# A change to a kernel

A Trainium2 kernel in raw Bass. Each change is traced through the code before it is run; then its result is given, and at the end why.

## The inputs

From the reference program:

~~~python
D_MODEL = 1024
BATCH = 1
SEQ = 256
DEPTH = 1
ATTN_HEADS = 8
HEAD_DIM = D_MODEL // 16
ATTN_WIDTH = ATTN_HEADS * HEAD_DIM
ROPE_DIM = HEAD_DIM // 4
ROPE_THETA = 500000.0
MOBA_BLOCK = 256
MOBA_TOP_K = 3
QUERY_CHUNK = 64
POOL_WINDOWS = (2, 4, 8, 16)
POOL_GROUPS = len(POOL_WINDOWS)
POOL_WIDTH = D_MODEL // 2
POOL_GROUP_DIM = POOL_WIDTH // POOL_GROUPS
N_BRANCHES = 2
IN_WIDTH = 3 * ATTN_WIDTH + POOL_WIDTH + N_BRANCHES * D_MODEL
D_FF = 2816
CONV_WIDTH = 3
EPS = 1e-6
NEG_INF = -1e30
MIX_WIDTH = D_MODEL
CONV_CH = MIX_WIDTH // 2
RWKV_CH = MIX_WIDTH - CONV_CH
RWKV_HEAD = 64
RWKV_HEADS = RWKV_CH // RWKV_HEAD
CONV_WIDTH_2 = 31
LORA_W = 64
LORA_A = 64
LORA_G = 128
RWKV_PROJ = 3 * RWKV_CH + LORA_W + LORA_A + LORA_G
IN_PROJ = 2 * CONV_CH + RWKV_PROJ
RWKV_SPLITS = [RWKV_CH, 2 * RWKV_CH, 3 * RWKV_CH, 3 * RWKV_CH + LORA_W, 3 * RWKV_CH + LORA_W + LORA_A]
PEER_HEADS = 8
PEER_NKEYS = 128
PEER_EXPERTS = PEER_NKEYS * PEER_NKEYS
PEER_DQ = 256
def setup_inputs(seed=0):
    out = dict(first_inputs(seed))
    for name, value in second_inputs(seed + 1).items():
        if name != "x":
            out[name + "_2"] = value
    return out
def setup_inputs(seed=0):
    import zlib
    import numpy as np
    out = dict(_drawn_inputs(seed))
    spreads = {}
    factors = {'norm_mix_g': 4.576,
     'b_gate': 2.944,
     'q_norm_g': 8.0,
     'k_norm_g': 8.0,
     'norm_ffn_g': 3.805,
     'conv_b': 3.99,
     'ada_b_2': 3.942,
     'norm_mix_g_2': 7.234,
     'conv_dw_b_2': 64.0,
     'conv_ln_w_2': 64.0,
     'conv_ln_b_2': 64.0,
     'rwkv_w2_2': 35.688,
     'rwkv_a0_2': 5.326,
     'rwkv_k_k_2': 41.128,
     'rwkv_k_a_2': 5.36,
     'rwkv_gn_w_2': 64.0,
     'rwkv_gn_b_2': 64.0,
     'norm_ffn_g_2': 64.0,
     'final_g_2': 8.066,
     'conv_dw_w_2': 4.813,
     'rwkv_w0_2': 7.643,
     'peer_w_q_2': 8.0,
     'peer_sub_keys_2': 8.0,
     'peer_u_2': 8.0,
     'peer_v_2': 8.0}
    for name, (base, spread) in spreads.items():
        noise = np.random.default_rng([zlib.crc32(name.encode()), seed]).standard_normal(out[name].shape)
        drawn = base * np.exp(spread * noise) if base else spread * noise
        out[name] = __import__('jax').numpy.asarray(drawn.astype(out[name].dtype))
    for name, factor in factors.items():
        out[name] = (out[name] * factor).astype(out[name].dtype)
    return out
~~~

## The kernel

This version passes the check below. Parts that the changes do not touch are left out, as marked.

~~~python
from contextlib import ExitStack
import concourse.bass as bass
from concourse import mybir
F32 = mybir.dt.float32
F32R = mybir.dt.float32r
U32 = mybir.dt.uint32
ACT = mybir.ActivationFunctionType
ALU = mybir.AluOpType
AX = mybir.AxisListType.X
P = 128
TOK = 256
D = 1024
KT = D // P
CHUNK = 1024
RING = 4
AHEAD = 3
# ... lines 17 to 19 left out
NKEY = 128
# ... lines 21 to 28 left out
W_Q = W_OUT2 + KT
EXP_U = W_Q + 2048 // P
EXP_V = EXP_U + NKEY
CHUNKS = EXP_V + NKEY
assert W_OUT2 % RING == 0
# ... lines 34 to 36 left out
assert ADA == ADA_EARLY + 32
# ... lines 38 to 41 left out
VECTORS = [
# ... lines 43 to 47 left out
    ("norm_ffn_g_2", 8), ("final_g_2", 8), ("eps", 3),
]
COL = {}
_at = 0
for _name, _n in VECTORS:
    COL[_name] = _at
    _at += _n
NVEC = _at
# ... lines 56 to 85 left out
def count_products():
# ... lines 87 to 92 left out
                if entry[3] == "act":
                    act += 1
                else:
                    dve += 1
            evicted.append((dve, act))
# ... lines 98 to 103 stand in the diff
    def mark(self, ins):
        ins.then_inc(self.sem, 1)
        self.n += 1
    def wait(self):
        self.eng.wait_ge(self.sem, self.n if self.i is None else self.i * self.per + self.n)
# ... lines 109 to 113 left out
    def leave(self, count):
        assert self.n - self.n0 == self.per, (self.n - self.n0, self.per)
        self.n = self.n0 + self.per * count
        self.i = None
def build(nc, ins, out):
    with ExitStack() as ctx:
        def sb(name, shape, dt=F32):
            return ctx.enter_context(nc.sbuf_tensor(name, shape, dt))
        sems = {}
        def sem(name):
            if name not in sems:
                sems[name] = ctx.enter_context(nc.semaphore(name))
            return sems[name]
        bank = [ctx.enter_context(nc.psum_tensor(f"bank{b}", [P, 512], F32)) for b in range(8)]
# ... lines 128 to 135 stand in the diff
        vec = sb("vec", [P, NVEC])
        mod = sb("mod", [P, ADA])
        gain = sb("gain", [P, KT])
        gain2 = sb("gain2", [P, 4])
        csil = sb("csil", [P, KT])
        pick = sb("pick", [P, 2])
        warm = sb("warm", [P, 1])
        kept = sb("kept", [P, KEPT])
        arena = sb("arena", [P, 32768])
        i0T = sb("i0T", [P, TOK])
        def V(name, n=1, at=0):
            return vec[:, COL[name] + at:COL[name] + at + n]
# ... lines 148 to 153 left out
        class Arena:
            def __init__(self, at, end=32768):
                self.at, self.end = at, end
            def __call__(self, n):
                a = self.at
                self.at += n
                assert self.at <= self.end, (self.at, self.end)
                return arena[:, a:a + n]
        def column(name, at, each, i):
            at += COL[name]
            return vec[:, at:at + 1] if isinstance(i, int) else vec[:, bass.ds(i * each + at, 1)]
# ... lines 165 to 192 left out
        assert A.at <= ada_at
# ... lines 194 to 206 left out
        xT, packed, consts, lora, wpool_d, keys_d = (ins[k] for k in ("xT", "vec", "consts", "lora", "w_pool", "keys"))
# ... lines 208 to 238 left out
        HALF = [slice(0, 64), slice(64, 128)]
# ... lines 240 to 280 left out
        DENSE_AT = 60
# ... lines 282 to 289 left out
        def h_group(b, i, lo):
            each = (TOP_FIRST if lo else NKEY - TOP_FIRST) * 4
            at = (0 if lo else SPLIT) + b * each
            flat = arena[:, at:at + each] if isinstance(i, int) else arena[:, bass.ds(i * 2 * each + at, each)]
            return flat.rearrange("p (e t) -> p e t", t=4)
        def by_four(ap):
# ... lines 296 to 301 stand in the diff
        x_flat = xres[:].rearrange("p a b -> p (a b)")
        spill = ins["spill"]
        S = sem
        landed = [S(f"landed{s}") for s in range(RING)]
        hi_ready, lo_ready, chunk_used = S("hi_ready"), S("lo_ready"), S("chunk_used")
# ... lines 307 to 309 left out
        def _(sp):
            def load(b, src, n, i=0, per=RING):
                if b >= RING:
                    sp.wait_ge(lo_ready, b - RING + 1 + per * i)
# ... lines 314 to 318 left out
            def load_all(b, src, n0, count):
                assert count % RING == 0
                with sp.Fori(0, count // RING) as i:
# ... lines 322 to 367 left out
            load_all(EXP_U, ins["u"], 0, NKEY)
            load_all(EXP_V, ins["v"], 0, NKEY)
# ... lines 370 to 373 left out
        def _(act):
            own = Chain(act, S("act_step"))
            def split(b, i=0, per=RING):
                if b >= CHUNKS:
                    return
                s = b % RING
                act.wait_ge(landed[s], 16 * (b // RING + 1) + 16 * (per // RING) * i)
                if b >= RING:
                    act.wait_ge(chunk_used, b - RING + 1 + per * i)
                act.activation(w_hi[:, s], raw[:, s], ACT.Copy).then_inc(hi_ready, 1)
            def splits(b, count):
                assert count % RING == 0
                with act.Fori(0, count // RING) as i:
# ... lines 387 to 392 left out
            def norm(n, shift=None):
# ... lines 394 to 396 left out
                for k in range(KT):
                    act.wait_ge(S("norm_y"), KT * n + k + 1)
                    if shift is None:
                        act.activation(x_hi[:, k], y_[:, k], ACT.Copy).then_inc(S("norm_hi"), 1)
                    else:
                        act.activation(x_hi[:, k], y_[:, k], ACT.Identity, bias=shift[:, k:k + 1])\
                           .then_inc(S("norm_hi"), 1)
            act.dma_start(vec[:, :], packed).then_inc(S("vec_landed"), 16)
# ... lines 405 to 418 left out
            for k in range(KT):
                act.activation(c_wide[:, k], ones[:, 0:32], ACT.Copy, scale=csil[:, k:k + 1]).then_inc(S("c_wide"), 1)
            def taken(b, dst, i=0, func=ACT.Copy, **kw):
                act.wait_ge(chunk_used, b + 1 + 4 * i)
# ... lines 423 to 432 left out
            def turned(h):
# ... lines 434 to 437 left out
                act.activation(pT[:, b], bank[2 + b][:, 0:384], ACT.Copy).then_inc(S("pT"), 1)
            def pool_taken(half):
                act.wait_ge(S("pool_mixed"), half + 1)
                for g in (2 * half, 2 * half + 1):
                    act.activation(pool_out[:, g], bank[6][:, (g % 2) * TOK:(g % 2) * TOK + TOK], ACT.Copy,
                                   scale=V("pool_scale", 1, g)).then_inc(S("pool_out"), 1)
            for j in range(32):
                split(j + AHEAD)
                act.wait_ge(chunk_used, j + 1)
                src = bank[j % 2][:, 0:TOK]
                if j < 12:
                    m = act.activation(qkv[:, j], src, ACT.Copy)
                elif j < 16:
                    if j == 12:
                        act.wait_ge(S("pads_zero"), 1)
                    m = act.activation(upool[:, j - 12, 16:272], src, ACT.Copy)
# ... lines 454 to 462 left out
                if j == 13:
                    for t in range(2):
                        act.wait_ge(S("v_turned"), t + 1)
                        act.activation(v_tok[:, t], bank[6 + t][:, :], ACT.Copy).then_inc(S("v_tok"), 1)
# ... lines 467 to 472 left out
                if j == 25:
                    act.wait_ge(S("head_out"), 4)
                    act.activation(f_hi[:, :], bank[4][:, 0:TOK], ACT.Copy).then_inc(S("branch_hi"), 1)
# ... lines 476 to 478 left out
            for f in range(1, 4):
                act.wait_ge(S("head_out"), HEADS)
                act.activation(x_hi[:, f], bank[4 + f // 2][:, (f % 2) * TOK:(f % 2) * TOK + TOK], ACT.Copy)\
# ... lines 482 to 485 left out
            for g in range(4):
                act.activation(x_hi[:, 4 + g], pool_out[:, g], ACT.Copy).then_inc(S("branch_hi"), 1)
# ... lines 488 to 494 left out
            for k in range(KT):
                act.wait_ge(S("mixed"), k // 2 + 1)
                if k == 0:
                    act.wait_ge(chunk_used, BRANCH + 8)
                act.activation(x_hi[:, k], mixed[:, k], ACT.Copy).then_inc(S("mixed_hi"), 1)
# ... lines 500 to 506 left out
            def ffn_step(q, i=0):
                b = FFN + 3 * q - 1 if q else FFN
                for h in range(2):
                    split(b + h + AHEAD, i, 12)
                    act.wait_ge(chunk_used, b + h + 1 + 12 * i)
# ... lines 512 to 514 left out
                    act.activation(upad[:, h, 2:258], bank[h][:, 0:TOK], ACT.Copy)
# ... lines 516 to 524 left out
                if q:
                    act.wait_ge(chunk_used, b + 3 + 12 * i)
                act.activation(f_hi[:, :], fa, ACT.Copy).then_inc(S("ffn_hi"), 1)
# ... lines 528 to 538 left out
            def mix_taken(n, dst, func=ACT.Copy, **kw):
                split(MIX + n + AHEAD)
                act.wait_ge(chunk_used, MIX + n + 1)
# ... lines 542 to 555 left out
            for f in range(4):
                half = slice((f % 2) * TOK, (f % 2) * TOK + TOK)
                act.activation(sw[:, f], bank[2 + f // 2][:, half], ACT.Sigmoid, bias=V("rwkv_w0_2", 1, f)).then_inc(S("decay"), 1)
            for f in range(4):
                half = slice((f % 2) * TOK, (f % 2) * TOK + TOK)
# ... lines 561 to 563 left out
            for f in range(2):
                act.activation(gg[:, 2 * f:2 * f + 2].rearrange("p a b -> p (a b)"), bank[6 + f][:, :], ACT.Copy).then_inc(S("g_out"), 1)
# ... lines 566 to 583 left out
            def token_major(n):
                act.wait_ge(S("turned"), n + 1)
                dst = (zt, bt, kt_, vt)[n // 2]
                act.activation(dst[:, n % 2], bank[(2, 3, 6, 7)[n % 4]][:, :], ACT.Copy).then_inc(S("tok_major"), 1)
            def tap_pair(m):
# ... lines 589 to 591 left out
                for f in (2 * g, 2 * g + 1):
                    ins_ = act.activation(tap_product[:, 2 * (m % 3) + f % 2], cy[:, f, tap:tap + 256], ACT.Copy,
# ... lines 594 to 606 left out
            for s, step in enumerate(NEUMANN):
                for b in range(4):
                    for k, (lhs, rhs, dst, how) in enumerate(step):
# ... lines 610 to 612 left out
                        act.activation(MAT[dst][:, b].rearrange("p a b -> p (a b)"), neu_bank(s, b, k), ACT.Copy)\
# ... lines 614 to 617 left out
            for c in range(2):
                act.wait_ge(S("m1T_prod"), c + 1)
                act.activation(m1T.rearrange("p f (t c s) -> p c t f s", t=2, c=2)[:, c], bank[2 + c][:, :].rearrange("p (t f s) -> p t f s", t=2, f=4),
                               ACT.Copy).then_inc(S("m1T"), 1)
# ... lines 622 to 624 left out
            for t in range(2):
                act.wait_ge(S("m2_prod"), t + 1)
                act.activation(m2[:, t], bank[t][:, :], ACT.Copy).then_inc(S("m2"), 1)
# ... lines 628 to 635 left out
            for f in range(2):
                act.wait_ge(S("y_prod"), 2)
                act.activation(yy.rearrange("p f (t c s) -> p c f t s", t=2, c=2)[:, f], bank[4 * f][:, :].rearrange("p (f t s) -> p f t s", f=4, t=2),
                               ACT.Copy).then_inc(S("y_out"), 1)
# ... lines 640 to 645 left out
            for f in range(4):
                act.wait_ge(S("conv_silu"), f + 1)
                act.activation(x_hi[:, f], co[:, f], ACT.Copy).then_inc(S("mixed_hi"), 1)
            act.wait_ge(S("y_var"), 1)
            act.activation(y_rstd, bank[4][:, 0:16], ACT.Sqrt, bias=V("eps", 1, 1), scale=1.0 / 64).then_inc(S("y_std"), 1)
            for f in range(4):
                act.wait_ge(S("y_done"), f // 2 + 1)
                act.activation(x_hi[:, 4 + f], yf[:, f], ACT.Copy).then_inc(S("mixed_hi"), 1)
# ... lines 654 to 661 left out
            def scores(h):
                act.wait_ge(S("scored"), h + 1)
                act.activation(s_sb[:, :, 2 * h:2 * h + 2], bank[4 + h % 4][:, :].rearrange("p (a b k) -> p a b k", a=2, b=2), ACT.Copy)\
                   .then_inc(S("scores"), 1)
            for j in range(16):
                split(W_Q + j + AHEAD)
                act.wait_ge(chunk_used, W_Q + j + 1)
                if j >= 8:
                    act.wait_ge(S("scored"), j // 2 - 3)
                act.activation(qT[:, j % 8], bank[j % 4][:, 0:TOK], ACT.Copy).then_inc(S("q_taken"), 1)
                if j >= 2 and j % 2 == 0:
                    scores(j // 2 - 1)
# ... lines 674 to 688 stand in the diff
                    m = act.activation(hot[:, g % 2, 0, k], hot[:, g % 2, 0, k], ACT.Copy, scale=gT[:, 4 * g + k:4 * g + k + 1])
# ... lines 690 to 705 stand in the diff
                if 2 <= n - DENSE_AT + 2 < GROUPS:
                    gates_in(n - DENSE_AT + 2)
            def v_hi(n, i=0):
                act.wait_ge(chunk_used, EXP_V + max(n - 3, 0) + 4 * i)
                act.activation(by_four(x_hi[:, n % 4]), h_chunk(n, i), ACT.Copy).then_inc(S("g_hi"), 1)
# ... lines 711 to 714 left out
            act.wait_ge(S("h_late"), NKEY - DENSE_AT)
            with act.Fori(0, TOP_FIRST // 4 - 1) as i:
                for p in range(4):
                    split(EXP_V + p + AHEAD, i)
                    v_hi(p + 3, i)
            for n in range(TOP_FIRST - 4, TOP_FIRST):
                split(EXP_V + n + AHEAD)
                v_hi(n + 3)
            with act.Fori(0, (NKEY - TOP_FIRST) // 4 - 1) as i:
                for n in range(TOP_FIRST, TOP_FIRST + 4):
                    split(EXP_V + n + AHEAD, i)
                    v_hi(n + 3, i)
            for p in range(4):
                n = NKEY - 4 + p
                split(EXP_V + n + AHEAD)
                if n + 3 < NKEY:
                    v_hi(n + 3)
            act.wait_ge(chunk_used, CHUNKS)
            for half in range(2):
                act.activation(y_tok[:, 1, half * 512:half * 512 + 512], bank[6 + half][:, :], ACT.Copy).then_inc(S("y_tok1"), 1)
# ... lines 735 to 741 left out
        def _(dve):
            own = Chain(dve, S("dve_step"))
            def split(b, i=0, per=RING):
                if b >= CHUNKS:
                    return
                s = b % RING
                dve.wait_ge(hi_ready, b + 1 + per * i)
                if b >= RING:
                    dve.wait_ge(chunk_used, b - RING + 1 + per * i)
                dve.tensor_tensor(w_lo[:, s], raw[:, s], w_hi[:, s].bitcast(F32), ALU.subtract).then_inc(lo_ready, 1)
            def splits(b, count):
                assert count % RING == 0
                with dve.Fori(0, count // RING) as i:
                    for p in range(RING):
                        split(b + p + AHEAD, i)
            def sum_squares(n, s_):
# ... lines 758 to 760 left out
                dve.sem_inc(S("norm_sum"), 1)
            def norm(n, g, shift=None):
                dve.wait_ge(S("norm_std"), n + 1)
                own.after(dve.reciprocal(rstd_, rstd_))
                for step in range(KT + 2):
# ... lines 766 to 772 left out
                    if shift is None:
                        dve.tensor_tensor(x_lo[:, k], y_[:, k], x_hi[:, k].bitcast(F32), ALU.subtract)\
                           .then_inc(S("norm_lo"), 1)
                    else:
                        dve.scalar_tensor_tensor(x_lo[:, k], y_[:, k], shift[:, k:k + 1], x_hi[:, k].bitcast(F32),
# ... lines 778 to 828 left out
            dve.sem_inc(S("picks"), 1)
# ... lines 830 to 852 left out
            for f in range(1, 4):
                dve.wait_ge(S("branch_hi"), 2 if f == 1 else 4)
                dve.tensor_tensor(x_lo[:, f], bank[4 + f // 2][:, (f % 2) * TOK:(f % 2) * TOK + TOK], x_hi[:, f].bitcast(F32),
# ... lines 856 to 858 left out
            for g in range(4):
                dve.wait_ge(S("branch_hi"), 4 + g + 1)
                dve.tensor_tensor(x_lo[:, 4 + g], pool_out[:, g], x_hi[:, 4 + g].bitcast(F32), ALU.subtract).then_inc(S("branch_lo"), 1)
# ... lines 862 to 865 left out
            dve.wait_ge(chunk_used, BRANCH + 4)
            for n in range(4):
                v = slice(2 * n, 2 * n + 2)
# ... lines 869 to 872 left out
            dve.wait_ge(chunk_used, BRANCH + 8)
            for n in range(5):
                if n < 4:
                    v = slice(2 * n, 2 * n + 2)
                    w = slice(8 + 2 * n, 10 + 2 * n)
# ... lines 878 to 881 left out
                for k in range(2 * n - 2, 2 * n) if n else ():
                    dve.wait_ge(S("mixed_hi"), k + 1)
                    dve.tensor_tensor(x_lo[:, k], mixed[:, k], x_hi[:, k].bitcast(F32), ALU.subtract).then_inc(S("mixed_lo"), 1)
            for k in range(KT):
                split(W_OUT + k + AHEAD)
                dve.wait_ge(chunk_used, W_OUT + k + 1)
# ... lines 888 to 915 left out
            dve.wait_ge(chunk_used, MIX)
            for n in range(4):
                v = slice(2 * n, 2 * n + 2)
# ... lines 919 to 970 left out
                own.mark(dve.tensor_tensor(kk[:, 2 * f:2 * f + 2], bank[2 + f][:, :].rearrange("p (a t) -> p a t", a=2), kk[:, 2 * f:2 * f + 2],
                                           ALU.mult))
            own.wait()
            own.after(dve.tensor_tensor(bf[:, :, :], kk[:, :, :], aa[:, :, :], ALU.mult))
            dve.wait_ge(S("shifted"), 10)
# ... lines 976 to 982 stand in the diff
            own.mark(dve.tensor_tensor(kf[:, :, :], xk, e2[:, :, :], ALU.mult))
            own.mark(dve.tensor_tensor(rf[:, :, :], xr, e1[:, :, :], ALU.mult))
            split(MIX + 13 + AHEAD)
# ... lines 986 to 992 stand in the diff
                own.after(dve.tensor_tensor(cy[:, n, 30:286], bank[n % 2][:, 0:TOK], sgb[:, n], ALU.mult))
                dve.sem_inc(S("conv_in"), 1)
                split(MIX + 14 + n + AHEAD)
            split(MIX + 18 + AHEAD)
            for f in range(4):
                dve.tensor_scalar(co[:, f], cy[:, f, 0:256], V("conv_dw_w_2", 1, 31 * f), V("conv_dw_b_2", 1, f), ALU.mult, ALU.add)\
                   .then_inc(S("own_taps"), 1)
            for n in range(18, 22):
                shift(n)
            dve.wait_ge(S("shifted"), 14)
            for f in range(2):
# ... lines 1004 to 1010 stand in the diff
                tap, f = 1 + ACT_TAPS + m // 4, m % 4
                src, w = cy[:, f, tap:tap + 256], V("conv_dw_w_2", 1, 31 * f + tap)
                if m < 4:
                    ins_ = dve.tensor_scalar(own_taps(f), src, w, None, ALU.mult)
                else:
# ... lines 1016 to 1022 left out
            for n, (kind, dst) in enumerate(GRAM):
                for b in range(4):
# ... lines 1025 to 1030 left out
                    dve.sem_inc(S("gram_masked"), 1)
# ... lines 1032 to 1056 left out
            assert taps == 4 * (30 - ACT_TAPS)
# ... lines 1058 to 1085 left out
                    dve.tensor_tensor(next(half), bank[4 - 2 * t + e][:, 0:TOK].rearrange("p (f i) -> p f i", f=4), next(half), ALU.add)\
                       .then_inc(S("sa"), 1)
            dve.wait_ge(S("tap_added"), 2 * ACT_TAPS)
            for f in range(2):
                v = slice(2 * f, 2 * f + 2)
# ... lines 1091 to 1097 stand in the diff
            dve.wait_ge(S("ln_mean"), 1)
            for f in range(4):
                dve.scalar_tensor_tensor(co[:, f], bank[1][:, 0:TOK], -1.0 / 512, co[:, f], ALU.mult, ALU.add).then_inc(S("ln_centred"), 1)
            for n in range(19, 22):
                split(MIX + n + AHEAD)
# ... lines 1103 to 1106 left out
            for f in range(2):
                dve.wait_ge(S("y_mean"), f + 1)
                v = slice(2 * f, 2 * f + 2)
# ... lines 1110 to 1116 left out
            for f in range(4):
                dve.wait_ge(S("mixed_hi"), KT + f + 1)
                dve.tensor_tensor(x_lo[:, f], co[:, f], x_hi[:, f].bitcast(F32), ALU.subtract).then_inc(S("mixed_lo"), 1)
            for f in range(2):
                v = slice(2 * f, 2 * f + 2)
# ... lines 1122 to 1124 left out
            for f in range(4):
                dve.wait_ge(S("mixed_hi"), KT + 5 + f)
                dve.tensor_tensor(x_lo[:, 4 + f], yf[:, f], x_hi[:, 4 + f].bitcast(F32), ALU.subtract).then_inc(S("mixed_lo"), 1)
            dve.wait_ge(lo_ready, W_OUT2 + AHEAD)
            for k in range(KT):
                split(W_OUT2 + k + AHEAD)
                dve.wait_ge(chunk_used, W_OUT2 + k + 1)
# ... lines 1132 to 1143 left out
            for h in range(HEADS):
# ... lines 1145 to 1147 left out
                        top16(s_sb[:, a, b], [vals[:, a, b, 0:8], vals[:, a, b, 8:16]], [idx_u[:, a, b, 0:8], idx_u[:, a, b, 8:16]])
                for a in range(2):
                    c3 = cand[:, a].rearrange("p (x y) -> p x y", x=16)
                    v0 = vals[:, a, 2 * h].rearrange("p (x y) -> p x y", y=1).broadcast_to([P, 16, 16])
                    v1 = vals[:, a, 2 * h + 1].rearrange("p (x y) -> p x y", x=1).broadcast_to([P, 16, 16])
# ... lines 1153 to 1159 stand in the diff
            own.after(dve.tensor_scalar(pu[:, 1], pos_u[:, :, :, :], 15, None, ALU.bitwise_and))
            own.after(dve.tensor_copy(poshl[:, :, :, :, :], pu[:, :, :, :, :]))
            next_split = POOL_SPLITS + AHEAD
            dve.wait_ge(lo_ready, EXP_U + next_split)
            def pick_half(c, a, half):
                q = slice(64 * half, 64 * half + 64)
# ... lines 1166 to 1177 left out
            for piece in pieces:
                for _ in piece:
                    done += 1
                    if done % 4:
                        split(EXP_U + next_split)
                        next_split += 1
            dve.wait_ge(S("gate_exp"), 1)
            own.after(dve.tensor_reduce(gsum[:, :, :], gate[:, :, :, :], AX, ALU.add))
# ... lines 1186 to 1197 stand in the diff
                    dve.wait_ge(S("dense"), g - 1)
                e = bank[4][:, :].rearrange("p (c t s) -> p c t s", c=2, s=1)[:, :, 4 * g:4 * g + 4].broadcast_to([P, 2, 4, 128])
                dve.tensor_tensor(hot[:, g % 2], iota.rearrange("p (c k s) -> p c k s", c=1, k=1).broadcast_to([P, 2, 4, 128]), e, ALU.is_equal)\
                   .then_inc(S("hots"), 1)
            def mix(g):
                dve.wait_ge(S("dense"), g + 1)
                dve.wait_ge(S("h_taken"), DENSE_AT + g)
                stored = DENSE_AT + g
                each = bank[6 + g % 2][:, :].rearrange("p (t e) -> p e t", t=4)
                for n0, n1 in ((0, TOP_FIRST), (TOP_FIRST, NKEY)):
# ... lines 1208 to 1213 left out
            def late(n):
                built = min((n - DENSE_AT + 1) * 4, TOK)
                dve.wait_ge(S("h_taken"), n + 1)
                dve.wait_ge(S("g_mixed"), built // 4)
                dst = h_chunk(n)[:, 0:built // 4]
                dve.tensor_tensor(dst, by_four(bank[n % RING][:, TOK:TOK + built]), dst, ALU.mult).then_inc(S("h_late"), 1)
            hots(0)
            hots(1)
# ... lines 1222 to 1229 stand in the diff
                    mix(g)
                if n == NKEY - 1:
# ... lines 1232 to 1239 stand in the diff
                   .then_inc(S("g_lo"), 1)
            for n in range(1, 3):
                v_lo(n)
            with dve.Fori(0, TOP_FIRST // 4 - 1) as i:
                for p in range(4):
                    split(EXP_V + p + AHEAD, i)
                    v_lo(p + 3, i)
            for n in range(TOP_FIRST - 4, TOP_FIRST):
                split(EXP_V + n + AHEAD)
                v_lo(n + 3)
            with dve.Fori(0, (NKEY - TOP_FIRST) // 4 - 1) as i:
                for n in range(TOP_FIRST, TOP_FIRST + 4):
                    split(EXP_V + n + AHEAD, i)
                    v_lo(n + 3, i)
            for p in range(4):
                n = NKEY - 4 + p
                split(EXP_V + n + AHEAD)
                if n + 3 < NKEY:
                    v_lo(n + 3)
            dve.wait_ge(chunk_used, CHUNKS)
# ... lines 1260 to 1270 left out
            for k in range(KT):
                own.mark(dve.scalar_tensor_tensor(arena[:, k * TOK:k * TOK + TOK], xres[:, k], V("final_g_2", 1, k), fr, ALU.mult, ALU.mult))
            own.wait()
            dve.sem_inc(S("out_ready"), 1)
        @block.gpsimd
        def _(pool):
            own = Chain(pool, S("pool_step"))
            def lo_part(b, i=0):
                pool.wait_ge(hi_ready, b + 1 + RING * i)
                pool.wait_ge(chunk_used, b - RING + 1 + RING * i)
                pool.tensor_tensor(w_lo[:, b % RING], raw[:, b % RING], w_hi[:, b % RING].bitcast(F32), ALU.subtract)\
                    .then_inc(lo_ready, 1)
# ... lines 1283 to 1295 left out
            pool.sem_inc(S("pooled"), 1)
            pool.wait_ge(S("own_taps"), 4)
            for m in range(2 * ACT_TAPS):
                v = slice(2 * (m % 2), 2 * (m % 2) + 2)
                pool.wait_ge(S("tap_made"), m + 1)
                if m >= 2:
                    pool.wait_ge(S("tap_added"), m - 1)
                pool.tensor_tensor(co[:, v], co[:, v], tap_product[:, 2 * (m % 3):2 * (m % 3) + 2], ALU.add).then_inc(S("tap_added"), 1)
            pool.wait_ge(lo_ready, W_Q + AHEAD)
# ... lines 1305 to 1310 stand in the diff
                pe.matmul(o, w, xh, start=start, stop=False, skip_group_check=True)
                pe.matmul(o, w, xl, start=False, stop=False, skip_group_check=True)
                return pe.matmul(o, wl, xh, start=False, stop=stop_, skip_group_check=True)
            def reduce(b, o, i=0, per=RING, xh=x_hi, xl=x_lo):
                s = b % RING
                pe.wait_ge(lo_ready, b + 1 + per * i)
# ... lines 1317 to 1322 stand in the diff
                pe.wait_ge(lo_ready, b + 1 + per * i)
                for n in range(8):
                    c = slice(n * P, n * P + P)
                    o = banks[n // 2][:, (n % 2) * TOK:(n % 2) * TOK + TOK]
                    m = three(o, w_hi[:, s, c], w_lo[:, s, c], xh, xl, first and n % 2 == 0, last)
                m.then_inc(chunk_used, 1)
            def modulation(n0, n1):
                for n in range(n0, n1):
# ... lines 1331 to 1335 left out
                    for e in range(2):
                        r = slice(64 * (k % 2) + 32 * e, 64 * (k % 2) + 32 * e + 32)
# ... lines 1338 to 1340 left out
            def modulation_turn(g):
                pe.wait_ge(S("picks"), 1)
                pe.wait_ge(S("ada_rows"), g + 1)
                for a in range(4):
                    m = pe.matmul(ada_bank(g)[:, a:a + 5:4], mod_rows[:, g % 2, a * P:a * P + P], pick[:, :], start=a == 0, stop=True,
                                  skip_group_check=True)
                m.then_inc(S("ada_turned"), 1)
            def sum_squares(n, k, s_):
                pe.wait_ge(S("norm_sq"), KT * n + k + 1)
                m = pe.matmul(bank[7][:, 0:TOK], ones, s_[:, k], start=k == 0, stop=k == KT - 1, skip_group_check=True)
# ... lines 1351 to 1355 left out
            def reduce_fresh(b, o, ready, before=0):
                s = b % RING
                pe.wait_ge(lo_ready, b + 1)
                for k in range(KT):
                    pe.wait_ge(S(ready), before + k + 1)
                    c = slice(k * P, k * P + P)
                    m = three(o, w_hi[:, s, c], w_lo[:, s, c], x_hi[:, k], x_lo[:, k], k == 0, k == KT - 1)
                m.then_inc(chunk_used, 1)
# ... lines 1364 to 1366 left out
            def score(h):
# ... lines 1368 to 1371 left out
                r = slice(p0, p0 + 64)
# ... lines 1373 to 1381 left out
            def attend(h):
# ... lines 1383 to 1388 left out
                v = slice(h * 64, h * 64 + 64)
# ... lines 1390 to 1402 left out
            for j in range(32):
                if j:
                    if j >= 2:
                        pe.wait_ge(S("tile_taken"), j - 1)
                    reduce(j, bank[j % 2][:, 0:TOK])
                if j == 8:
                    pe.wait_ge(S("consts_landed"), 16)
                    pe.wait_ge(S("qk_sq"), 4)
                    for n in range(8):
                        for t in range(2):
                            m = pe.matmul(bank[2][:, 16 * t + 2 * n:16 * t + 2 * n + 2], sq[:, n, t * P:t * P + P], C("head")[:, 0:65:64],
                                          start=n + t == 0, stop=True, skip_group_check=True)
# ... lines 1415 to 1457 left out
            for k in range(4):
                pe.wait_ge(S("branch_lo"), k + 1)
                spread(BRANCH + k, bank[0:4], *((f_hi[:, :], f_lo[:, :]) if k == 0 else (x_hi[:, k], x_lo[:, k])), k == 0, k == 3)
# ... lines 1461 to 1464 left out
            for k in range(4):
                pe.wait_ge(S("branch_lo"), 4 + k + 1)
                spread(BRANCH + 4 + k, bank[4:8], x_hi[:, 4 + k], x_lo[:, 4 + k], k == 0, k == 3)
            reduce_fresh(W_OUT, bank[0][:, 0:TOK], "mixed_lo")
            for k in range(1, KT):
                if k >= 4:
                    pe.wait_ge(S("x_added"), k - 3)
                reduce(W_OUT + k, bank[k % 4][:, 0:TOK])
# ... lines 1473 to 1480 left out
            reduce(FFN + 1, bank[1][:, 0:TOK])
            def ffn_step(q, i=0):
                b = FFN + 3 * q - 1
                for h in range(2):
                    pe.wait_ge(S("up_taken"), 2 * q - 1 + h + 8 * i)
                    reduce(b + h, bank[h][:, 0:TOK], i, 12)
# ... lines 1487 to 1500 left out
            reduce(MIX + 1, bank[1][:, 0:TOK])
            def mix(n0, n1):
                for n in range(n0, n1):
# ... lines 1504 to 1511 left out
                    reduce(MIX + n, bank[n % 2][:, 0:TOK])
# ... lines 1513 to 1530 left out
            def head_sums(o, x):
                for f in range(4):
                    for t in range(2):
                        m = pe.matmul(o[:, 8 * t + 2 * f:8 * t + 2 * f + 2], x[:, f, t * P:t * P + P], C("head")[:, 0:65:64],
                                      start=f + t == 0, stop=True, skip_group_check=True)
# ... lines 1536 to 1544 left out
            pe.wait_ge(S("kk_sq"), 1)
            head_sums(bank[2], rf).then_inc(S("kk_ssq"), 1)
            mix(11, 12)
            pe.wait_ge(S("kk_norm"), 2)
            for f in range(4):
                m = head_spread(bank[2 + f // 2], kk_rstd, f)
# ... lines 1551 to 1564 stand in the diff
                for t in range(2):
                    if n >= 2:
                        pe.wait_ge(S("tok_major"), 2 * n - 3 + t)
                    for f in range(4):
                        m = pe.transpose(bank[(2, 3, 6, 7)[(2 * n + t) % 4]][:, f * P:f * P + P], src[:, f, t * P:t * P + P], ident)
                    m.then_inc(S("turned"), 1)
# ... lines 1571 to 1575 left out
                t, p0 = b // 2, 64 * (b % 2)
                return x[p0:p0 + 64, k, t * P + 64 * c:t * P + 64 * c + 64]
            for n, ((l, r), _) in enumerate(GRAM):
                for b in range(4):
                    if n == 0 and b == 0:
                        pe.wait_ge(S("shifted"), 14)
# ... lines 1582 to 1588 stand in the diff
                        for c, rc in enumerate(HALF):
                            m = pe.matmul(bank[2 * b + n][rc, k * 64:k * 64 + 64], fm(feat[l], b, k, c), fm(feat[r], b, k, c), start=True, stop=True)
                    m.then_inc(S("gram"), 1)
            for s, step in enumerate(NEUMANN):
                for b in range(4):
# ... lines 1594 to 1617 left out
            def per_head(t):
                for h in range(8):
                    for rc in HALF:
                        yield 2 * t + h % 2, h // 2, rc, slice(h * 64, h * 64 + 64)
# ... lines 1622 to 1629 left out
            for c, rc in enumerate(HALF):
                for t in range(2):
                    for h in range(8):
                        b, k, p0, v = 2 * t + h % 2, h // 2, 64 * (h % 2), slice(h * 64, h * 64 + 64)
# ... lines 1634 to 1644 left out
            for c in range(4):
                t, r = c // 2, slice(64 * (c % 2), 64 * (c % 2) + 64)
                for h in range(8):
                    at = t * TOK + (h // 2) * 64
                    o = bank[2 + c % 2][64 * (h % 2):64 * (h % 2) + 64, at:at + 64]
                    v = slice(h * 64, h * 64 + 64)
# ... lines 1651 to 1653 left out
            for c in range(4):
                t, r = c // 2, slice(64 * (c % 2), 64 * (c % 2) + 64)
                for h in range(8):
                    at = t * TOK + (h // 2) * 64
                    o = bank[4 + c % 2][64 * (h % 2):64 * (h % 2) + 64, at:at + 64]
                    v = slice(h * 64, h * 64 + 64)
# ... lines 1660 to 1663 left out
            for c in range(1, 3):
                pe.wait_ge(S("state"), c)
                for h in range(8):
                    r = slice(64 * (h % 2), 64 * (h % 2) + 64)
# ... lines 1668 to 1670 left out
            for c in range(4):
                t = c // 2
                for h in range(8):
                    r = slice(64 * (h % 2), 64 * (h % 2) + 64)
                    m = pe.matmul(bank[4 - 2 * t + h % 2][64 * (c % 2):64 * (c % 2) + 64, (h // 2) * 64:(h // 2) * 64 + 64], m1T[r, h // 2, 64 * c:64 * c + 64],
# ... lines 1676 to 1682 stand in the diff
            def y_place(h, t, c):
                f, r = h // 2, HALF[h % 2]
                return bank[4 * c][r, f * P + t * 64:f * P + t * 64 + 64]
            for h in range(8):
                for t in range(2):
                    for c, rc in enumerate(HALF):
                        r, f, at = HALF[h % 2], h // 2, t * P + 64 * c
                        m = pe.matmul(y_place(h, t, c), st[r, 2 * t + c, f], rf[r, f, at:at + 64], start=h < 2 and t == 0, stop=False,
                                      skip_group_check=True)
# ... lines 1692 to 1697 left out
            for h in range(8):
                for t in range(2):
                    pe.wait_ge(S("sa"), 2 * t + 2)
                    b, k, v = 2 * t + h % 2, h // 2, slice(h * 64, h * 64 + 64)
                    for left, right in ((sa, RB), (vt, RK)):
                        for c, rc in enumerate(HALF):
                            m = pe.matmul(y_place(h, t, c), left[rc, t, v], right[rc, b, k], start=False, stop=left is vt, skip_group_check=True)
# ... lines 1705 to 1718 left out
            for k in range(1, KT):
                if k >= 4:
                    pe.wait_ge(S("x_added"), KT + 4 + k - 3)
                reduce(W_OUT2 + k, bank[k % 4][:, 0:TOK])
# ... lines 1723 to 1738 left out
            for j in range(1, 16):
                if j >= 4:
                    pe.wait_ge(S("q_taken"), j - 3)
                reduce(W_Q + j, bank[j % 4][:, 0:TOK])
# ... lines 1743 to 1750 left out
                m.then_inc(S("dense"), 1)
            for n in range(NKEY):
                if n < 4:
                    pe.wait_ge(S("q_taken"), 13 + n)
                elif n - 4 < DENSE_AT:
# ... lines 1756 to 1766 stand in the diff
                            pe.transpose(bank[4][:, c * TOK + a * P:c * TOK + a * P + P], isel[:, c, a].rearrange("p h k -> p (h k)"), ident)
                    for a in range(2):
                        m = pe.transpose(bank[5][:, a * P:a * P + P], gate[:, a].rearrange("p h k -> p (h k)"), ident)
                    m.then_inc(S("routing_turned"), 1)
                if 0 <= n - DENSE_AT < GROUPS:
                    dense(n - DENSE_AT)
            def v_step(n, i=0, first=False, last=False):
                pe.wait_ge(S("g_lo"), n + 1 + 4 * i)
                s = (EXP_V + n) % RING
                pe.wait_ge(lo_ready, EXP_V + n + 1 + RING * i)
                for a in range(2):
                    t = slice(a * P, a * P + P)
                    xh, xl = (x[:, t] for x in (v_pair(n) if isinstance(i, int) else v_pair(n % 4 + 4)))
                    for left, right, begins, ends in ((xh, w_hi, first, False), (xh, w_lo, False, False), (xl, w_hi, False, last)):
                        for half in range(2):
                            m = pe.matmul(bank[4 + 2 * a + half][:, :], left, right[:, s, half * 512:half * 512 + 512],
                                          start=begins, stop=ends, skip_group_check=True)
                m.then_inc(chunk_used, 1)
            v_step(0, first=True)
            for n in range(1, 4):
                v_step(n)
            with pe.Fori(0, NKEY // 4 - 2) as i:
                for p in range(4):
                    v_step(4 + p, i)
            for n in range(NKEY - 4, NKEY):
                v_step(n, last=n == NKEY - 1)
# ... lines 1793 to 1833 left out
def kernel(**inputs):
# ... lines 1835 to 1854 left out
    arrays = {
        "xT": g["x"][0].T.reshape(KT, P, TOK).transpose(1, 0, 2).reshape(P, -1),
        "vec": np.concatenate([vectors[n] if n in vectors else columns(g[n]) for n, _ in VECTORS], 1),
# ... lines 1858 to 1860 left out
        "keys": g["peer_sub_keys_2"].reshape(16, NKEY, P).transpose(2, 0, 1).reshape(P, -1),
# ... lines 1862 to 1870 left out
        "u": g["peer_u_2"].reshape(NKEY, NKEY, KT, P).transpose(1, 3, 2, 0).reshape(NKEY, P, CHUNK),
        "v": g["peer_v_2"].reshape(NKEY, NKEY, D).transpose(1, 0, 2),
# ... lines 1873 to 1882 left out
~~~

## The check

Each version is built for the chip and then run in the instruction-level simulator with its race detector on. The run must end, and the outputs must be finite and agree with the reference within bounds. A version can fail by a data race, a semaphore race, a deadlock, NaN or inf, wrong values, a read of memory that it has not written, or a refusal by the build. The simulator fills memory that was never written with NaN and refuses most reads of bytes that still belong to an earlier tile.

## Change 1, to the kernel above

~~~diff
--- before.py
+++ after.py
@@ -98,6 +98,8 @@
     return prod, evicted
 PROD, EVICTED = count_products()
 ACT_TAPS = 20
+RK_AT, FACTORS_AT, BONUS_READ_AT, CONV_OUT_AT = 1, 2, 3, 4
+BEST_SHIFTED_AT, GATE_DONE_AT, GT_AT = 1, 2, 3
 class Chain:
     def __init__(self, eng, sem):
         self.eng, self.sem, self.n, self.i, self.per, self.n0 = eng, sem, 0, None, 0, 0
@@ -128,8 +130,8 @@
         raw = sb("raw", [P, RING, CHUNK])
         w_hi = sb("w_hi", [P, RING, CHUNK], F32R)
         w_lo = sb("w_lo", [P, RING, CHUNK], F32R)
-        x_hi = sb("x_hi", [P, KT, TOK], F32R)
-        x_lo = sb("x_lo", [P, KT, TOK], F32R)
+        x_pair = sb("x_pair", [P, KT, 2, TOK], F32R)
+        x_hi, x_lo = x_pair[:, :, 0], x_pair[:, :, 1]
         f_hi = sb("f_hi", [P, TOK], F32R)
         f_lo = sb("f_lo", [P, TOK], F32R)
         xres = sb("xres", [P, KT, TOK])
@@ -296,6 +298,10 @@
             return ap.rearrange("p (g t) -> p g t", t=4)
         hot = xres[:].rearrange("p a b -> p (a b)").rearrange("p (b c k s) -> p b c k s", b=2, c=2, k=4)
         gT = i0T
+        def paired(n):
+            return DENSE_AT <= n < NKEY - 1
+        right = vec[:, 0:TOK]
+        assert COL["final_g_2"] >= TOK
         def v_pair(n):
             return (f_hi[:, :], f_lo[:, :]) if n == 0 else (x_hi[:, n % 4], x_lo[:, n % 4])
         y_tok = tiles(arena[:, 8192:10240], 2, 1024)
@@ -674,15 +680,21 @@
             def h_step(n):
                 if n <= DENSE_AT:
                     split(EXP_U + n + AHEAD)
-                act.wait_ge(chunk_used, EXP_U + n + 1)
+                if paired(n):
+                    act.wait_ge(S("u_added"), n - DENSE_AT + 1)
+                else:
+                    act.wait_ge(chunk_used, EXP_U + n + 1)
                 b, built = bank[n % RING], min(max(n - DENSE_AT + 1, 0) * 4, TOK)
                 if built:
                     m = act.activation(b[:, TOK:TOK + built], b[:, 0:built], ACT.Gelu)
                 if built < TOK:
                     m = act.activation(h_chunk(n)[:, built // 4:], by_four(b[:, built:TOK]), ACT.Gelu)
                 m.then_inc(S("h_taken"), 1)
-                if DENSE_AT <= n < NKEY - 1:
-                    split(EXP_U + n + AHEAD + 1)
+            def right_half(n):
+                act.wait_ge(chunk_used, EXP_U + n + 1)
+                if n > DENSE_AT:
+                    act.wait_ge(S("u_added"), n - DENSE_AT)
+                act.activation(right, bank[n % RING][:, TOK:2 * TOK], ACT.Copy).then_inc(S("u_right"), 1)
             def gates_in(g):
                 act.wait_ge(S("hots"), g + 1)
                 for k in range(4):
@@ -690,16 +702,19 @@
                 m.then_inc(S("hots_gated"), 1)
             for n in range(NKEY):
                 if n == EXP_AT:
-                    act.wait_ge(S("best_shifted"), 1)
+                    act.wait_ge(S("gate_made"), BEST_SHIFTED_AT)
                     act.activation(gate[:, :, :, :], gate[:, :, :, :], ACT.Exp).then_inc(S("gate_exp"), 1)
                 if n == DENSE_AT:
-                    act.wait_ge(S("gT"), 1)
+                    act.wait_ge(S("gate_made"), GT_AT)
                     act.wait_ge(S("x_moved"), 16)
                     gates_in(0)
                     gates_in(1)
                 if n == NKEY - 1:
                     act.wait_ge(S("g_mixed"), GROUPS)
                     act.activation(by_four(f_hi[:, :]), h_chunk(0), ACT.Copy).then_inc(S("g_hi"), 1)
+                if paired(n):
+                    right_half(n)
+                    split(EXP_U + n + AHEAD + 1)
                 h_step(n)
                 if n == 0:
                     scores(7)
@@ -976,7 +991,7 @@
             for f in range(4):
                 own.mark(dve.scalar_tensor_tensor(aa[:, f], xr[:, f], V("rwkv_r_k_2", 1, f), xk[:, f], ALU.mult, ALU.mult))
             own.wait()
-            dve.sem_inc(S("rk"), 1)
+            dve.sem_inc(S("mixer_made"), 1)
             split(MIX + 12 + AHEAD)
             dve.wait_ge(S("e2"), 1)
             own.mark(dve.tensor_tensor(bf[:, :, :], bf[:, :, :], e2[:, :, :], ALU.mult))
@@ -986,7 +1001,7 @@
             dve.wait_ge(S("e3"), 1)
             own.after(dve.scalar_tensor_tensor(zf[:, :, :].rearrange("p a b -> p (a b)"), kk[:, :, :].rearrange("p a b -> p (a b)"), -1.0,
                                                sw[:, :, :].rearrange("p a b -> p (a b)"), ALU.mult, ALU.mult))
-            dve.sem_inc(S("factors"), 1)
+            dve.sem_inc(S("mixer_made"), 1)
             dve.wait_ge(S("gated"), 5)
             for n in range(4):
                 dve.wait_ge(chunk_used, MIX + 14 + n + 1)
@@ -1004,7 +1019,7 @@
                 dve.wait_ge(S("bonus_sum"), f + 1)
                 own.mark(dve.tensor_tensor(bon[:, 2 * f:2 * f + 2], bank[4 + f][:, :].rearrange("p (a t) -> p a t", a=2), xv[:, 2 * f:2 * f + 2], ALU.mult))
             own.wait()
-            dve.sem_inc(S("bonus_read"), 1)
+            dve.sem_inc(S("mixer_made"), 1)
             def mask(name):
                 return C(name, 64).rearrange("p (a s) -> p a s", a=1).broadcast_to([P, 4, 64])
             def own_tap(m):
@@ -1091,7 +1106,7 @@
                 dve.wait_ge(S("own_taps"), 4 * (31 - ACT_TAPS))
                 own.mark(dve.tensor_tensor(co[:, v], bank[6 + f][:, :].rearrange("p (a t) -> p a t", a=2), co[:, v], ALU.add))
             own.wait()
-            dve.sem_inc(S("conv_out"), 1)
+            dve.sem_inc(S("mixer_made"), 1)
             for f in range(4):
                 bonus_gate(f)
             own.wait()
@@ -1153,7 +1168,7 @@
                     own.after(dve.tensor_tensor(c3, v0, v1, ALU.add))
                     top16(cand[:, a], [best[:, a, h, 0:8], best[:, a, h, 8:16]], [pos_u[:, a, h, 0:8], pos_u[:, a, h, 8:16]])
             own.after(dve.tensor_tensor(gate[:, :, :, :], best[:, :, :, :], best[:, :, :, 0:1].broadcast_to([P, 2, 8, 16]), ALU.subtract))
-            dve.sem_inc(S("best_shifted"), 1)
+            dve.sem_inc(S("gate_made"), 1)
             pu = poshu.bitcast(U32)
             own.mark(dve.tensor_copy(idf[:, :, :, :], idx_u[:, :, :, :]))
             own.mark(dve.tensor_scalar(pu[:, 0], pos_u[:, :, :, :], 4, None, ALU.logical_shift_right))
@@ -1186,12 +1201,12 @@
             own.after(dve.reciprocal(gsum[:, :, :], gsum[:, :, :]))
             own.after(dve.tensor_tensor(gate[:, :, :, :], gate[:, :, :, :],
                                         gsum.rearrange("p a (h y) -> p a h y", y=1).broadcast_to([P, 2, 8, 16]), ALU.mult))
-            dve.sem_inc(S("gate_done"), 1)
+            dve.sem_inc(S("gate_made"), 1)
             while next_split < TURN_AT + AHEAD + 1:
                 split(EXP_U + next_split)
                 next_split += 1
             dve.wait_ge(S("routing_turned"), 1)
-            dve.tensor_copy(gT[:, :], bank[5][:, 0:TOK]).then_inc(S("gT"), 1)
+            dve.tensor_copy(gT[:, :], bank[5][:, 0:TOK]).then_inc(S("gate_made"), 1)
             dve.wait_ge(S("x_moved"), 16)
             def hots(g):
                 if g >= 2:
@@ -1222,8 +1237,14 @@
             while next_split <= DENSE_AT + AHEAD:
                 split(EXP_U + next_split)
                 next_split += 1
+            def add_right(n):
+                dve.wait_ge(S("u_right"), n - DENSE_AT + 1)
+                b = bank[n % RING]
+                dve.tensor_tensor(b[:, 0:TOK], b[:, 0:TOK], right, ALU.add).then_inc(S("u_added"), 1)
             for n in range(DENSE_AT, NKEY):
                 g = n - DENSE_AT
+                if paired(n):
+                    add_right(n)
                 if g + 2 < GROUPS:
                     hots(g + 2)
                 if g < GROUPS:
@@ -1232,8 +1253,7 @@
                     dve.wait_ge(S("g_hi"), 1)
                     dve.tensor_tensor(by_four(f_lo[:, :]), h_chunk(0), by_four(f_hi[:, :].bitcast(F32)), ALU.subtract).then_inc(S("g_lo"), 1)
                 late(n)
-                if n < NKEY - 1:
-                    split(EXP_U + n + AHEAD + 1)
+            dve.wait_ge(lo_ready, EXP_V + AHEAD)
             def v_lo(n, i=0):
                 dve.wait_ge(S("g_hi"), n + 1 + 4 * i)
                 dve.tensor_tensor(by_four(x_lo[:, n % 4]), h_chunk(n, i), by_four(x_hi[:, n % 4].bitcast(F32)), ALU.subtract)\
@@ -1305,6 +1325,13 @@
             with pool.Fori(0, (16 + POOL_SPLITS) // RING) as i:
                 for p in range(RING):
                     lo_part(W_Q + p + AHEAD, i)
+            first = EXP_U + DENSE_AT + AHEAD + 1
+            pool.wait_ge(lo_ready, first)
+            with pool.Fori(0, (NKEY - DENSE_AT - 1) // RING) as i:
+                for p in range(RING):
+                    lo_part(first + p, i)
+            for b in range(first + (NKEY - DENSE_AT - 1) // RING * RING, EXP_V + AHEAD):
+                lo_part(b)
         @block.tensor
         def _(pe):
             def three(o, w, wl, xh, xl, start, stop_):
@@ -1317,6 +1344,14 @@
                 for k in range(KT):
                     c = slice(k * P, k * P + P)
                     m = three(o, w_hi[:, s, c], w_lo[:, s, c], xh[:, k], xl[:, k], k == 0, k == KT - 1)
+                m.then_inc(chunk_used, 1)
+            def reduce_pair(b, o):
+                s = b % RING
+                pe.wait_ge(lo_ready, b + 1)
+                for k in range(KT):
+                    c = slice(k * P, k * P + P)
+                    pe.matmul(o[:, :], w_hi[:, s, c], x_pair[:, k].rearrange("p a t -> p (a t)"), start=k == 0, stop=False, skip_group_check=True)
+                    m = pe.matmul(o[:, 0:TOK], w_lo[:, s, c], x_hi[:, k], start=False, stop=k == KT - 1, skip_group_check=True)
                 m.then_inc(chunk_used, 1)
             def spread(b, banks, xh, xl, first, last, i=0, per=RING):
                 s = b % RING
@@ -1551,14 +1586,14 @@
                 if f % 2:
                     m.then_inc(S("kk_spread"), 1)
             mix(12, 18)
-            pe.wait_ge(S("rk"), 1)
+            pe.wait_ge(S("mixer_made"), RK_AT)
             for f in range(4):
                 m = pe.matmul(bank[4 + f // 2][:, (f % 2) * TOK:(f % 2) * TOK + TOK], C("head"), aa[:, f], start=True, stop=True)
                 if f % 2:
                     m.then_inc(S("bonus_sum"), 1)
             def turn_factor(n, src):
                 if n == 0:
-                    pe.wait_ge(S("factors"), 1)
+                    pe.wait_ge(S("mixer_made"), FACTORS_AT)
                     pe.wait_ge(S("g_out"), 2)
                 if n == 3:
                     pe.wait_ge(S("shifted"), 14)
@@ -1582,7 +1617,7 @@
                     if n == 0 and b == 1:
                         pe.wait_ge(S("tok_major"), 6)
                     if n == 0 and b == 2:
-                        pe.wait_ge(S("bonus_read"), 1)
+                        pe.wait_ge(S("mixer_made"), BONUS_READ_AT)
                     if n == 0 and b == 3:
                         pe.wait_ge(S("tok_major"), 8)
                     for k in range(4):
@@ -1676,7 +1711,7 @@
                                   st[r, c, h // 2], start=True, stop=True)
                 if c % 2:
                     m.then_inc(S("sa_prod"), 1)
-            pe.wait_ge(S("conv_out"), 1)
+            pe.wait_ge(S("mixer_made"), CONV_OUT_AT)
             for f in range(4):
                 m = pe.matmul(bank[1][:, 0:TOK], ones, co[:, f], start=f == 0, stop=f == 3)
             m.then_inc(S("ln_mean"), 1)
@@ -1756,11 +1791,14 @@
                     pe.wait_ge(S("h_taken"), n - 3)
                 else:
                     pe.wait_ge(S("h_late"), n - 3 - DENSE_AT)
-                reduce(EXP_U + n, bank[n % RING][:, 0:TOK])
+                if paired(n):
+                    reduce_pair(EXP_U + n, bank[n % RING])
+                else:
+                    reduce(EXP_U + n, bank[n % RING][:, 0:TOK])
                 if n == 0:
                     score(7)
                 if n == TURN_AT:
-                    pe.wait_ge(S("gate_done"), 1)
+                    pe.wait_ge(S("gate_made"), GATE_DONE_AT)
                     pe.wait_ge(S("scores"), 8)
                     for c in range(2):
                         for a in range(2):
~~~

### Trace

1. The diff in order.
- Constants `RK_AT..CONV_OUT_AT` = 1..4 and `BEST_SHIFTED_AT, GATE_DONE_AT, GT_AT` = 1, 2, 3.
- SBUF `x_hi`, `x_lo` become views of one `x_pair [P, KT, 2, TOK]`.
- `paired(n)` is true for n = 60..126; `right = vec[:, 0:256]`, with an assert on `COL["final_g_2"]`.
- ACT: `h_step` waits on `u_added` where paired and its trailing split goes; new `right_half`; that split moves to the main loop before `h_step(n)`; waits move to `gate_made`.
- DVE: seven increments move to `mixer_made` and `gate_made`; new `add_right`; the splits of the dense loop go; a wait on `lo_ready` is added before `v_lo`.
- Pool: takes over `lo_part` from `EXP_U + 64`.
- PE: `reduce_pair` writes a whole bank 0..3 for paired n; waits are renamed.

2. Merged semaphores. `mixer_made` is raised by `dve.sem_inc` at rk, factors, bonus_read and conv_out, in that order in DVE's program, each after `own.wait()` or `own.after`. PE waits for 1, 2, 3, 4 in the same order. `gate_made` goes to 1 before DVE waits for `gate_exp`, to 2 after it, and to 3 by the `gT` copy, which waits for `routing_turned`, itself behind PE's wait for 2. Each value names one event, so this closes.

3. `x_pair`. `x_pair[:, k].rearrange("p a t -> p (a t)")` is 512 contiguous elements: x_hi in columns 0..255, x_lo in 256..511. The size equals the two former tensors. Printed users index `x_hi[:, k]`, a contiguous 256. Users in left-out lines cannot be judged.

4. `reduce_pair` arithmetic. The left half gets w_hi·x_hi + w_lo·x_hi and the right half w_hi·x_lo; their sum is the product of `three`. `start=k == 0` is on the 512-wide matmul alone, so one clear covers the bank and the later matmuls accumulate. 512 fp32 is 2 KiB, exactly one bank, which the Trainium skill's PSUM page permits.

5. Does the full-bank write hit a Gelu result still unread in the right half? For n = 64 PE waits `h_late >= 1`, which is late(60); for n = 126, `h_late >= 63`, late(122). For n = 60..63 it waits `h_taken >= n - 3`, and tiles 56..59 used only the left half. Closed by those waits.

6. `right` and its single buffer. `right_half(61)` waits `u_added >= 1`, so add_right(60) has read it. `add_right` has one PSUM input and one SBUF input, legal for VectorE. ACT's Gelu of tile n waits `u_added >= n - 59`, after DVE's write, so bank n % 4 has one engine at a time: PE, ACT, DVE, ACT, DVE. `final_g_2` and `eps` lie at or beyond column 256, and the other columns belong to earlier phases as far as printed.

7. Handover of w_lo. DVE's loop `while next_split <= DENSE_AT + AHEAD` ends with chunk EXP_U + 63, so `lo_ready` reaches EXP_U + 64. Pool's `first` is EXP_U + 64 and it waits for that value. 67 // 4 = 16 trips cover EXP_U + 64..127; the tail covers EXP_U + 128..130, where EXP_V + AHEAD = EXP_U + 131. DVE then waits `lo_ready >= EXP_U + 131` and resumes at that chunk. Each chunk is made once.

8. Order of w_hi on ACT. `hi_ready` is a plain count: a consumer of chunk b waits `hi_ready >= b + 1`, which holds only if ACT splits chunks in ascending order. Is it still ascending at n = 60?
- n = 59: not paired; `h_step(59)` does `split(EXP_U + 62)`. hi_ready reaches EXP_U + 63.
- n = 60: paired. The main loop does `right_half(60)`, then `split(EXP_U + n + AHEAD + 1)` = chunk EXP_U + 64. Only afterwards does `h_step(60)` run `if n <= DENSE_AT: split(EXP_U + n + AHEAD)` = chunk EXP_U + 63.
- n = 61: chunk EXP_U + 65; `h_step(61)` has no split.

In the earlier version the trailing split stood at the end of `h_step`, so 63 preceded 64. The move swaps them.

9. Can the early split of 64 proceed without 63? It waits for `landed[0]` and `chunk_used >= EXP_U + 61`. EXP_U is a multiple of 4 (W_OUT2 % 4 == 0, plus 8, plus 16), so 64 is slot 0 and 63 is slot 3. Its load waits `lo_ready >= EXP_U + 61`, which chunks up to EXP_U + 60 meet, and `right_half(60)` already waited for the matching `chunk_used`. Nothing holds it for 63, so there is no deadlock here.

10. The consumer. DVE runs `split(EXP_U + 63)` in the `while` loop before `add_right(60)`: `dve.wait_ge(hi_ready, EXP_U + 64)`, plus `chunk_used >= EXP_U + 60`. The increment from EXP_U + 63 to EXP_U + 64 now comes from the activation on slot 0. DVE is released and reads `w_hi[:, 3]`, while ACT's next activation writes `w_hi[:, 3]` for chunk 63 and raises the count only to EXP_U + 65. Nothing orders that read with that write. The old content is chunk 59, so w_lo of chunk 63 could also come out as raw63 − w_hi59.

11. Does another wait order them? DVE's earlier waits reach `routing_turned`, `x_moved`, `lo_ready` and gating events, none of which needs chunk 63. ACT does not wait for DVE's split of 63 before its own either. Pool's first wait, `hi_ready >= EXP_U + 65`, comes after both activations and is sound; from 65 on the order is ascending again.

12. Weighing. Merged counts, bank handover, pairing arithmetic and the Pool ranges close. The swap of chunks 63 and 64 on ACT leaves DVE's read of w_hi slot 3 unordered with ACT's write on every schedule. The race detector should report it before any output is compared; stale values would be the consequence behind it. A data race is forecast.

Verdict before the run: it fails with a data race (chance of passing: 4 in 100).

### Result

The version failed with a data race.

~~~text
RaceCondition: Single-core race (core 0)
READ(w_hi) without proper synchronization with prior op WRITE(w_hi) which is Activation instruction #811, but this READ is only synchronized with Activation instructions through #810.
Prior Instruction I-2417 : ACT Activation wait:S[chunk_used]>=220 out=[dt.float32r@w_hi_set+3072:[[4096, 128], [1, 1024]]] in=[dt.float32@raw_set+3072:[[4096, 128], [1, 1024]], 0, 1, 0] func=ActivationFunctionType.Copy  update:S[hi_ready]++1
Current Instruction I-5728 : DVE TensorTensor wait:S[chunk_used]>=220 out=[dt.float32r@w_lo_set+3072:[[4096, 128], [1, 1024]]] in=[dt.float32@raw_set+3072:[[4096, 128], [1, 1024]], dt.float32@w_hi_set+3072:[[4096, 128], [1, 1024]]] op=AluOpType.subtract  update:S[lo_ready]++1
~~~

## Trying a fix

Step 8 of the trace found this. Activation #811, I-2417, is the split of chunk EXP_U + 63 into slot 3 (offset 3072, `chunk_used` >= 220); DVE's I-5728 subtracts that slot but is synchronized only through #810, the split of chunk EXP_U + 64 that ACT now makes first.

~~~diff
--- before.py
+++ after.py
@@ -679,5 +679,5 @@
                     scores(j // 2 - 1)
             def h_step(n):
-                if n <= DENSE_AT:
+                if n < DENSE_AT:
                     split(EXP_U + n + AHEAD)
                 if paired(n):
@@ -714,4 +714,6 @@
                     act.activation(by_four(f_hi[:, :]), h_chunk(0), ACT.Copy).then_inc(S("g_hi"), 1)
                 if paired(n):
+                    if n == DENSE_AT:
+                        split(EXP_U + n + AHEAD)
                     right_half(n)
                     split(EXP_U + n + AHEAD + 1)
~~~

ACT now splits 62, 63, 64 in ascending order, each once, so `hi_ready` >= EXP_U + 64 includes the write of slot 3. The moved split waits only for `chunk_used` >= EXP_U + 60, less than `right_half(60)` needs, so no new cycle arises. Pool and DVE ranges are unchanged. What remains is a fault hidden behind the first: the paired banks, the reuse of `vec` as `right`, or left-out users of `x_hi`. The printed waits cover these. Chance of passing: 85 in 100.

The patched version passed the check.

The pass confirms that ascending splits on ACT close the race and that nothing hidden behind it fails the check; the patched version was not run on a chip. Two sentences of the try need correcting: the moved split waits for `landed[3]` as well as for `chunk_used`, and its load needs only `lo_ready` >= EXP_U + 60 in the printed lines, so this closes no cycle there; and printed waits cannot cover users of `x_hi` or `vec` in left-out lines, for which only the check speaks. The patch cures the fault and adds no wait. It keeps the whole change: only chunk EXP_U + 63 moves, to before `right_half(60)`, and each later split still follows its own `right_half(n)`. No other printed split has its order swapped.

## Why change 1 failed

`hi_ready` is a plain count, so `dve.wait_ge(hi_ready, b + 1 + per * i)` names chunk b only while ACT splits chunks in ascending order. The rule comes from that wait and the single increment in ACT's `split`. Before the change the late split stood at the end of `h_step`, behind the early one, which kept the order at n = 60.

A chip could be harmed too: the Trainium skill's architecture page says that engines run in parallel and synchronize only through semaphores, so `w_lo` could be formed from chunk 59's `w_hi`.

The trace in hindsight. Step 8 decided it by running n = 59 and n = 60 on ACT; steps 10 and 11 carried the swap to the unordered read of slot 3, and the result bears them out. Step 3 (other users of `x_hi`) and step 6 (earlier readers of `vec`) rested partly on left-out lines; the patched version keeps both edits and the check raised no objection to them. Step 11 also leans on events whose producers are partly left out, and the message agrees with its conclusion.

To carry over. When a change moves a step that raises a counting semaphore, list that step's order on its engine at the boundary trip, where an old call and the moved one both run, and check that each count still names the item its waiter reads.
